# A change to a kernel

A Trainium2 kernel in raw Bass for eight cores. Each change is traced through the code before it is run; then its result is given, and at the end why.

## The inputs

From the reference program:

~~~python
D_MODEL = 1024
BATCH = 8
SEQ = 4096
DEPTH = 4
GRID_W = 64
CTX_LEN = 256
D_FF = 2752
N_MOD = 9
EPS = 1e-6
D_FOURIER = D_MODEL // 2
FOURIER_CH = 128
FOURIER_GROUPS = D_FOURIER // FOURIER_CH
D_SGU = D_MODEL // 2
SGU_CH = 128
SGU_GROUPS = D_SGU // SGU_CH
CHUNK = 128
HEAD_DIM = 128
N_HEADS = D_MODEL // HEAD_DIM
N_KV_HEADS = 2
GROUP = N_HEADS // N_KV_HEADS
ROPE_AXIS_DIM = HEAD_DIM // 2
ROPE_THETA = 10000.0
Q_BLOCK = 128
def setup_inputs(seed: int = 0) -> dict:
    key = jax.random.key(seed)
    ks = jax.random.split(key, 24)
    n_even = (DEPTH + 1) // 2
    n_odd = DEPTH // 2
    def nrm(k, shape, fan_in, s=1.0):
        return s * jax.random.normal(k, shape, jnp.float32) * (fan_in ** -0.5)
    def gain(k, shape):
        return 1.0 + 0.05 * jax.random.normal(k, shape, jnp.float32)
    return {
        "x": jax.random.normal(ks[0], (BATCH, SEQ, D_MODEL), jnp.float32),
        "c": jax.random.normal(ks[1], (BATCH, D_MODEL), jnp.float32),
        "ctx": jax.random.normal(ks[2], (BATCH, CTX_LEN, D_MODEL), jnp.float32),
        "c_ctx": jax.random.normal(ks[3], (D_MODEL,), jnp.float32),
        "w_mod": nrm(ks[4], (DEPTH, D_MODEL, N_MOD * D_MODEL), D_MODEL, 0.5),
        "b_mod": 0.02 * jax.random.normal(ks[5], (DEPTH, N_MOD * D_MODEL), jnp.float32),
        "g_ffn1": gain(ks[6], (DEPTH, D_MODEL)),
        "w_ffn1_gu": nrm(ks[7], (DEPTH, D_MODEL, 2 * D_FF), D_MODEL),
        "w_ffn1_down": nrm(ks[8], (DEPTH, D_FF, D_MODEL), D_FF),
        "g_mix": gain(ks[9], (DEPTH, D_MODEL)),
        "g_ffn2": gain(ks[10], (DEPTH, D_MODEL)),
        "w_ffn2_gu": nrm(ks[11], (DEPTH, D_MODEL, 2 * D_FF), D_MODEL),
        "w_ffn2_down": nrm(ks[12], (DEPTH, D_FF, D_MODEL), D_FF),
        "g_final": gain(ks[13], (D_MODEL,)),
        "w_in_ab": nrm(ks[14], (n_even, D_MODEL, D_FOURIER + 2 * D_SGU), D_MODEL),
        "g_v": gain(ks[15], (n_even, SGU_GROUPS, SGU_CH)),
        "w_s": nrm(ks[16], (n_even, SGU_GROUPS, CHUNK, CHUNK), CHUNK, 0.5),
        "b_s": 1.0 + 0.02 * jax.random.normal(ks[17], (n_even, SGU_GROUPS, CHUNK), jnp.float32),
        "w_out_ab": nrm(ks[18], (n_even, D_FOURIER + D_SGU, D_MODEL), D_FOURIER + D_SGU),
        "w_qkv": nrm(ks[19], (n_odd, D_MODEL, (N_HEADS + 2 * N_KV_HEADS) * HEAD_DIM), D_MODEL),
        "g_q": gain(ks[20], (n_odd, HEAD_DIM)),
        "g_k": gain(ks[21], (n_odd, HEAD_DIM)),
        "w_o": nrm(ks[22], (n_odd, N_HEADS * HEAD_DIM, D_MODEL), N_HEADS * HEAD_DIM),
    }
~~~

## The kernel

This version passes the check below. Parts that the changes do not touch are left out, as marked.

~~~python
import numpy as np
from contextlib import ExitStack
import ml_dtypes
import concourse.bass as bass
import concourse.mybir as mybir
from concourse.bass_utils import run_bass_kernel_spmd
F32 = mybir.dt.float32
BF16 = mybir.dt.bfloat16
AF = mybir.ActivationFunctionType
ALU = mybir.AluOpType
AX = mybir.AxisListType
D = 1024
DFF = 2752
NMOD = 9
EPS = 1e-6
KC = 8
FCH = 22
GRID_W = 64
TC = 256
HD = 128
NH = 8
NKV = 2
class Res:
    __slots__ = ("w", "r")
    def __init__(self):
        self.w = None
        self.r = {}
def mkres(n):
    return [Res() for _ in range(n)]
# ... lines 30 to 32 left out
        self.cnt = 0
class Prog:
    def __init__(self, nc, es):
        self.nc = nc
        self.es = es
        self.eng = {}
        for name, e in (("pe", nc.tensor), ("act", nc.scalar), ("dve", nc.vector),
                        ("pool", nc.gpsimd), ("sp", nc.sync)):
            sem = es.enter_context(nc.semaphore("s_" + name))
            self.eng[name] = dict(e=e, sem=sem, cnt=0, seen={})
# ... lines 43 to 49 left out
    def tile(self, name, shape, dt, off, n, split=False):
        size = (2 if dt == BF16 else 4) * int(np.prod(shape[1:]))
        self.uid += 1
        t = self.nc.alloc_sbuf_tensor_at("%s_a%d" % (name, self.uid), shape, dt, offset=self.base + off)
        lo = self.base + off
        self.where[id(t)] = (t, lo, lo + size)
        res = mkres(n)
        for i, r in enumerate(res):
            if split:
                self._own(r, lo + i * size // n, lo + (i + 1) * size // n)
            else:
                self._own(r, lo, lo + size)
        return t, res, size
# ... lines 63 to 72 left out
    def chan(self, kind="sp"):
        lst = self.ch_kind.setdefault(kind, [])
        idx = self.ch_kidx.get(kind, 0)
        if idx == len(lst):
            sem = self.es.enter_context(self.nc.semaphore("c%s%d" % (kind, idx)))
            c = Chan(sem)
            lst.append(c)
            self.pool_ch.append(c)
        self.ch_kidx[kind] = idx + 1
        return lst[idx]
    def _wait(self, en, ev):
        sem, val, owner = ev
        if owner == en and en == "pe":
            return
        E = self.eng[en]
        k = id(sem)
        if E["seen"].get(k, 0) >= val:
            return
        E["e"].wait_ge(sem, val)
        E["seen"][k] = val
    def _deps(self, en, reads, writes):
# ... lines 94 to 106 left out
        for ev in evs.values():
            self._wait(en, ev)
# ... lines 109 to 116 left out
    def op(self, en, fn, reads=(), writes=()):
        self._deps(en, reads, writes)
        E = self.eng[en]
        ins = fn(E["e"])
        E["cnt"] += 1
        ins.then_inc(E["sem"], 1)
        ev = (E["sem"], E["cnt"], en)
        self._commit(ev, reads, writes)
        return ev
    def dma(self, en, ch, out, in_, reads=(), writes=()):
        self._deps(en, reads, writes)
        E = self.eng[en]
        if ch.cnt:
            self._wait(en, (ch.sem, ch.cnt, None))
        ins = E["e"].dma_start(out=out, in_=in_)
        ch.cnt += 16
        ins.then_inc(ch.sem, 16)
        ev = (ch.sem, ch.cnt, None)
        self._commit(ev, reads, writes)
        return ev
    def barrier(self):
        sp = self.eng["sp"]
        for name, E in self.eng.items():
            if name != "sp" and E["cnt"] > 0:
                self._wait("sp", (E["sem"], E["cnt"], name))
        for c in self.pool_ch:
            if c.cnt:
                self._wait("sp", (c.sem, c.cnt, None))
        sp["cnt"] += 1
        sp["e"].sem_inc(sp["sem"], 1)
        ev = (sp["sem"], sp["cnt"], "sp")
        for name in self.eng:
            if name != "sp":
                self._wait(name, ev)
        for name, E in self.eng.items():
            for n2, E2 in self.eng.items():
                E["seen"][id(E2["sem"])] = E2["cnt"]
            for c in self.pool_ch:
                E["seen"][id(c.sem)] = c.cnt
        self.ch_kidx = {}
class G:
    pass
class Seq:
# ... lines 160 to 163 left out
        self.nt = nt
        self.ntiles = T // nt
        self.half = [mkres(2) for _ in range(self.ntiles)]
    def tile_ap(self, i, c0=0, c1=KC):
        return self.ap[c0 * 128:c1 * 128, i * self.nt:(i + 1) * self.nt].rearrange(
            "(k p) t -> p k t", p=128)
_UID = [0]
SKIP = set()
def sb(es, nc, name, shape, dt):
# ... lines 173 to 324 stand in the diff
        P.op("act", lambda e, c=c, s=s: e.activation(out=sq[s][:, :nt], in_=xt[:, c, :nt], func=AF.Square),
             reads=[R_x[c]], writes=[R_sq[s]])
        P.op("pe", lambda e, c=c, s=s: e.matmul(g.ps[bank][:, :nt], lhsT=g.ones_dm[:, :], rhs=sq[s][:, :nt],
                                                start=(c == 0), stop=(c == KC - 1)),
             reads=[R_sq[s]], writes=[g.Rps[bank]])
    P.op("act", lambda e: e.activation(out=sd[:, :nt], in_=g.ps[bank][:, :nt], func=AF.Ln, bias=g.eps_t[:, 0:1],
                                       scale=1.0), reads=[g.Rps[bank]], writes=[R_sd])
    P.op("act", lambda e: e.activation(out=rstd[:, :nt], in_=sd[:, :nt], func=AF.Exp, scale=-0.5),
         reads=[R_sd], writes=[R_rstd])
def emit_modnorm(P, g, l, n, s, xt, R_x, nt, hT, hoff, R_h, W):
    emit_norm_stats(P, g, xt, R_x, nt, W["sq"], W["R_sq"], W["bank"], W["rstd"], W["R_rstd"], W["sd"], W["R_sd"])
    for c in range(KC):
        ts = c % 2
# ... lines 338 to 347 stand in the diff
    W["R_sq"] = mkres(2)
    W["t"] = [sb(es, nc, "nt%d" % i, [128, 512], F32) for i in range(2)]
    W["R_t"] = mkres(2)
# ... lines 351 to 356 left out
def final_phase(P, g, seq, dst):
    nc = P.nc
    L = g.L
    with ExitStack() as es:
        xt = [sb(es, nc, "fxt%d" % i, [128, KC, 512], F32) for i in range(2)]
        R_x = [mkres(KC) for _ in range(2)]
# ... lines 363 to 372 left out
        ch_o = [P.chan(), P.chan()]
        nt = seq.nt
        oc = 0
        for i in range(seq.ntiles):
            sx = i % 2
            yf, R_yf = yfs[sx], R_yfs[sx]
            rstd, R_rstd, sd, R_sd = rstds[sx], R_rstds[sx], sds[sx], R_sds[sx]
            P.dma("sp", ch_x[sx], xt[sx][:, :, :nt], seq.tile_ap(i), reads=seq.half[i], writes=R_x[sx])
            emit_norm_stats(P, g, xt[sx], R_x[sx], nt, sq, R_sq, 0, rstd, R_rstd, sd, R_sd)
# ... lines 382 to 388 stand in the diff
                for h in range(2):
                    q = qq * 2 + h
                    for c in range(KC):
                        bank = 1 + h * 2 + c // 4
                        P.op("pe", lambda e, c=c, q=q, bank=bank: e.transpose(
                            out=g.ps[bank][:, (c % 4) * 128:(c % 4 + 1) * 128], in_=yf[:, c, q * 128:(q + 1) * 128],
                            identity=g.ident[:, :]), reads=[R_yf[c]], writes=[g.Rps[bank]])
# ... lines 396 to 408 left out
        P.barrier()
# ... lines 410 to 422 left out
    sq, R_sq, bank = W["sq"], W["R_sq"], W["bank"]
# ... lines 424 to 432 left out
        def f(c=c):
            sq_op(c)
            if c >= 1:
                st_op(c - 1)
# ... lines 437 to 439 left out
def norm_fin(P, g, nt, W):
    bank = W["bank"]
    P.op("act", lambda e: e.activation(out=W["sd"][:, :nt], in_=g.ps[bank][:, :nt], func=AF.Ln, bias=g.eps_t[:, 0:1],
                                       scale=1.0), reads=[g.Rps[bank]], writes=[W["R_sd"]])
    P.op("act", lambda e: e.activation(out=W["rstd"][:, :nt], in_=W["sd"][:, :nt], func=AF.Exp, scale=-0.5),
         reads=[W["R_sd"]], writes=[W["R_rstd"]])
def norm_apply_thunks(P, g, l, n, s, xt, R_x, nt, hT, hoff, R_h, W):
    def f(c):
        ts = c % 2
# ... lines 449 to 462 stand in the diff
        for i in range(ns):
            tl = [(seqx, 2 * i, 0), (seqx, 2 * i + 1, 1)]
            if i == ns - 1 and seqc is not None:
                tl.append((seqc, 0, 2))
            supers.append((jb, tl))
    NS = len(supers)
    o = [0]
    def at(name, shape, dt, n, split=False):
        t, r, sz = P.tile("f_" + name, shape, dt, o[0], n, split)
        o[0] += sz
        return t, r
    act, _ = at("act", [128, FCH, 1024], BF16, 1)
# ... lines 475 to 478 left out
    hT, _ = at("hT", [128, KC, 1024], BF16, 1)
    R_h = [mkres(KC) for _ in range(3)]
# ... lines 481 to 484 left out
    xt, R_x = [], []
# ... lines 486 to 504 left out
    rstd, R_rstd = at("rstd", [128, 512], F32, 1)
    R_rstd = R_rstd[0]
    actc, R_actc = at("actc", [128, FCH * 256], BF16, 1)
    R_actc = R_actc[0]
    hTc, _ = at("hTc", [128, KC, 256], BF16, 1)
    for r in R_h[2]:
        P.inherit(r, hTc)
    xc = actc[:, 0:4096].bitcast(F32).rearrange("p (k t) -> p k t", k=KC)
    actcv = actc[:, :].rearrange("p (f t) -> p f t", f=FCH)
    W = dict(sq=sq, R_sq=R_sq, t=sg, R_t=R_sg, rstd=rstd, R_rstd=R_rstd, sd=rstd, R_sd=R_rstd, bank=0)
    ch_x = [[P.chan(), P.chan()] for _ in range(3)]
    ch_st = [[P.chan(), P.chan()] for _ in range(3)]
# ... lines 517 to 523 stand in the diff
            return
        wts = jobs[supers[q // FCH][0]][2]
        l_ = jobs[supers[q // FCH][0]][0]
# ... lines 527 to 533 left out
        l_, n_, wts = jobs[jb][:3]
        P.dma("pool", ch_wd[q], wd[:, q, :, :], wts[2][l_, q, :, :].rearrange("p (f d) -> p f d", f=FCH),
              writes=[R_wd[q]])
    def load_half(tile, slot, hf):
        seq, ti, kind = tile
        c0 = hf * 4
        P.dma("sp", ch_x[slot][hf], xt[slot][:, c0:c0 + 4, :seq.nt], seq.tile_ap(ti, c0, c0 + 4),
              reads=[seq.half[ti][hf]], writes=R_x[slot][c0:c0 + 4])
    def store_half(tile, slot, hf):
        seq, ti, kind = tile
        c0 = hf * 4
        P.dma("sp", ch_st[slot][hf], seq.tile_ap(ti, c0, c0 + 4), xt[slot][:, c0:c0 + 4, :seq.nt],
                   reads=R_x[slot][c0:c0 + 4], writes=[seq.half[ti][hf]])
# ... lines 547 to 551 left out
        seq, ti, kind = tile
        l_, n_ = jobs[jb][:2]
        x_, Rx_ = src_of(tile, slot)
        nt = seq.nt
        hh, off = h_of(kind)
# ... lines 557 to 580 left out
        seq, ti, kind = tile
        nt = seq.nt
# ... lines 583 to 587 left out
        hh, off = h_of(kind)
# ... lines 589 to 603 left out
    def phase_b(tile, slot, jb, side, mid=None):
        seq, ti, kind = tile
        l_, n_ = jobs[jb][:2]
        nt = seq.nt
        side = sorted(side, key=lambda x: x[0])
        pos = 0
        si = 0
        for dch in range(KC):
            ob = 5 + st["o"] % 2
            st["o"] += 1
            for f in range(FCH):
# ... lines 615 to 623 left out
                while si < len(side) and side[si][0] <= pos:
                    side[si][1]()
                    si += 1
# ... lines 627 to 633 stand in the diff
                    mid(dch // 4)
        while si < len(side):
            side[si][1]()
# ... lines 637 to 646 stand in the diff
        for _, f in sorted(norm_side(supers[0][1][i], i, 0, 0, 2, 40, 1), key=lambda x: x[0]):
            f()
    pend_wd = [(0, q) for q in range(4)]
    cur = [0, 1, 2]
# ... lines 651 to 656 stand in the diff
        hasc = len(tl) == 3
        s0, s1, s2 = cur
        if hasc and si == 0:
# ... lines 660 to 690 stand in the diff
            side0 = norm_side(nx[1][0], s2, nx[0], 40 if hasc else 8, 10, 140 if hasc else 120, 4)
            if len(nx[1]) == 3:
                side1 = norm_side(nx[1][2], None, nx[0], 2, 4, 44, 3)
# ... lines 694 to 704 stand in the diff
    nc = P.nc
    j = l // 2
    T = seqx.T
    nh = T // 256
    ntx = seqx.ntiles
    with ExitStack() as es:
# ... lines 711 to 713 left out
        brow = sb(es, nc, "e_brow", [1, 512], F32)
# ... lines 715 to 723 left out
        chw = P.chan("pool")
        chs = P.chan()
# ... lines 726 to 772 left out
            def load(i):
                seq, ti, kind = tiles[i]
                P.dma("sp", ch_x[i % 2], xt[i % 2][:, :, :seq.nt], seq.tile_ap(ti), reads=seq.half[ti], writes=R_x[i % 2])
# ... lines 776 to 871 left out
        P.barrier()
        wout = sb(es, nc, "e_wout", [128, KC, D], BF16)
        R_w = Res()
        chw = P.chan("pool")
# ... lines 876 to 954 left out
            P.dma("sp", ch_x[i % 2], xt[i % 2][:, :, :seq.nt], seq.tile_ap(ti), reads=seq.half[ti], writes=R_x[i % 2])
# ... lines 956 to 975 left out
        P.barrier()
        es4.close()
        xt = [sb(es, nc, "e_xt%d" % i, [128, KC, 512], F32) for i in range(2)]
        R_x = [mkres(KC) for _ in range(2)]
# ... lines 980 to 983 left out
        for i, (seq, ti) in enumerate(ptiles):
# ... lines 985 to 988 left out
            for dch in range(KC):
                ob = 7 if dch % 2 == 0 else 0
                for k in range(KC):
                    src, R = (fT, R_f[seq.s][k]) if k < 4 else (sgu, R_sgu[rs])
                    P.op("pe", lambda e: e.matmul(
                        g.ps[ob][:, :nt], lhsT=wout[:, k, dch * 128:(dch + 1) * 128], rhs=src[:, k % 4, col:col + nt],
                        start=(k == 0), stop=(k == KC - 1)), reads=[R_w, R], writes=[g.Rps[ob]])
# ... lines 996 to 1002 stand in the diff
        P.barrier()
def odd_mixer(P, g, l, seqx, seqc, last):
    nc = P.nc
    j = l // 2
    T = seqx.T
# ... lines 1008 to 1010 left out
    with ExitStack() as es:
# ... lines 1012 to 1017 left out
        with ExitStack() as es2:
# ... lines 1019 to 1048 left out
                return hs
            def head_finish(gcol, hs, nt, rope, sx, dst_ap, Rdst):
                bank = 2 + hs
                P.op("act", lambda e: e.activation(out=hsq[hs][:, :nt], in_=g.ps[bank][:, :nt], func=AF.Square),
# ... lines 1053 to 1063 stand in the diff
                rbank = 6 + hs
                if rope:
                    P.op("pe", lambda e: e.matmul(g.ps[rbank][:, :nt], lhsT=g.rotm[:, :], rhs=t1b[hs][:, :nt],
                                                  start=True, stop=True), reads=[R_t1b[hs]], writes=[g.Rps[rbank]])
# ... lines 1068 to 1092 left out
                P.dma("sp", ch_x, xt[:, :, :nt], seq.tile_ap(ti), reads=seq.half[ti], writes=R_x)
# ... lines 1094 to 1114 left out
        P.barrier()
        with ExitStack() as es2:
# ... lines 1117 to 1144 left out
                P.dma("sp", ch_x[sx], xt[sx][:, :, :seq.nt], seq.tile_ap(ti), reads=seq.half[ti], writes=R_x[sx])
# ... lines 1146 to 1245 left out
            def proj_out(idx, dch):
                seq, ti = qtiles[idx]
                nt = seq.nt
                sx = idx % 2
# ... lines 1250 to 1256 stand in the diff
                        load_x(idx + 2)
            pend = []
            def proj_thunks(idx):
# ... lines 1260 to 1306 left out
        P.barrier()
def build_program(T, L=4, debug_stream=False):
    nc = bass.Bass("TRN2", target_bir_lowering=False)
    g = G()
    g.L = L
    n_even = (L + 1) // 2
    n_odd = max(L // 2, 1)
    def din(name, shape, dt=F32):
# ... lines 1315 to 1328 stand in the diff
                din("w_ffn2_down", [L, 4, 128, FCH * 256]))
    g.d_win = din("w_in_ab", [n_even, D, 1536])
    g.d_gv = din("g_v", [n_even, 4, 128])
    g.d_ws = din("w_s", [n_even, 4, 128, 128])
# ... lines 1333 to 1340 stand in the diff
    g.d_dftc = din("k_dftc", [3, 128, 128])
    nbe = (T // 4 + 1 + EVB - 1) // EVB
    g.d_dfte = din("k_dfte", [nbe, 2, 128, T // 256, EVB], BF16)
# ... lines 1344 to 1352 left out
    with ExitStack() as es:
        P = Prog(nc, es)
        g.psum = es.enter_context(nc.psum_tensor("ps", [128, 8, 512], F32))
# ... lines 1356 to 1387 stand in the diff
            if even:
                if "even" not in SKIP:
                    even_mixer(P, g, l, seqx, seqc)
            else:
                if "odd" not in SKIP:
                    odd_mixer(P, g, l, seqx, seqc, last)
# ... lines 1394 to 1400 stand in the diff
            P.dma("sp", chd, dbg_c[:, :], cT[:, :], reads=[r for h in seqc.half for r in h], writes=[g.R_out])
        final_phase(P, g, seqx, y)
    return nc
# ... lines 1404 to 1418 left out
    cc, sc_ = dft(128, 128 ** -0.5)
# ... lines 1420 to 1429 left out
    c2, s2 = dft(TC, TC ** -0.5)
    k["k_dftctx"] = np.stack([c2.astype(np.float32), s2.astype(np.float32)]).astype(bf)
    rows = T // GRID_W
# ... lines 1433 to 1438 left out
    k["k_rope"] = np.stack([np.cos(full).T, np.sin(full).T]).astype(np.float32)
    return k
_CACHE = {}
# ... lines 1442 to 1462 stand in the diff
        gu = f(inputs[nm + "_gu"])[:L].reshape(L, KC, 128, 2, DFF)
        nf = FCH - 1
        shared[nm + "_gu"] = np.ascontiguousarray(
# ... lines 1466 to 1472 left out
    n_even = (L + 1) // 2
    n_odd = max(L // 2, 1)
    for nm in ("w_in_ab", "g_v", "w_s", "b_s", "w_out_ab"):
# ... lines 1476 to 1483 stand in the diff
    c = f(inputs["c"])
    maps = []
    for b in range(B):
# ... lines 1487 to 1493 stand in the diff
    x = np.asarray(inputs["x"])
    B, T, _ = x.shape
    L = 4
# ... lines 1497 to 1504 left out
~~~

## The check

Each version is built for the chip and then run in the instruction-level simulator with its race detector on. The run must end, and the outputs must be finite and agree with the reference within bounds. A version can fail by a data race, a semaphore race, a deadlock, NaN or inf, wrong values, a read of memory that it has not written, or a refusal by the build. The simulator fills memory that was never written with NaN and refuses most reads of bytes that still belong to an earlier tile.

## Change 1, to the kernel above

~~~diff
--- before.py
+++ after.py
@@ -173,152 +173,119 @@
     _UID[0] += 1
     return es.enter_context(nc.sbuf_tensor("%s_%d" % (name, _UID[0]), shape, dt))
 def prologue(P, g):
-    nc = P.nc
     L = g.L
-    R_c = Res()
-    P.op("dve", lambda e: e.memset(g.ones_dm[:, :], 1.0 / D), writes=[R_c])
-    P.op("dve", lambda e: e.memset(g.ones_hd[:, :], 1.0 / HD), writes=[R_c])
-    P.op("dve", lambda e: e.memset(g.ones_1[:, :], 1.0), writes=[R_c])
-    P.op("dve", lambda e: e.memset(g.one11[:, :], 1.0), writes=[R_c])
-    P.op("dve", lambda e: e.memset(g.ones_b[:, :], 1.0), writes=[R_c])
-    P.op("dve", lambda e: e.memset(g.ones_q[:, :], 0.0), writes=[R_c])
-    P.op("dve", lambda e: e.memset(g.ones_q[:, 0:1], 1.0), writes=[R_c])
-    ch = P.chan()
-    P.dma("sp", ch, g.ident[:, :], g.d_ident[:, :], writes=[R_c])
-    P.dma("sp", ch, g.rotm_f[:, :], g.d_rot[:, :], writes=[R_c])
-    P.dma("sp", ch, g.dftc_f[:, :, :], g.d_dftc.rearrange("a p n -> p a n"), writes=[R_c])
-    P.op("dve", lambda e: e.tensor_copy(out=g.rotm[:, :], in_=g.rotm_f[:, :]), reads=[R_c], writes=[R_c])
-    P.op("dve", lambda e: e.tensor_copy(out=g.dftc[:, :, :], in_=g.dftc_f[:, :, :]), reads=[R_c], writes=[R_c])
-    with ExitStack() as es:
-        crow = sb(es, nc, "crow", [1, 2, D], F32)
-        grow = sb(es, nc, "grow", [1, 3 * L + 1, D], F32)
-        qkrow = sb(es, nc, "qkrow", [1, 4, HD], F32)
-        brow = sb(es, nc, "brow", [1, NMOD * D], F32)
-        R_brow = Res()
-        ch_b = P.chan()
-        sc = sb(es, nc, "sc", [128, KC, 2], F32)
-        NP = 9
-        PW = NMOD * D // NP
-        wm = [sb(es, nc, "wm%d" % i, [128, KC, PW], BF16) for i in range(2)]
-        scb = sb(es, nc, "scb", [128, KC, 2], BF16)
-        R_rows = Res()
-        ch2 = P.chan()
-        P.dma("sp", ch2, crow[0:1, 0, :], g.d_c[0:1, :], writes=[R_rows])
-        P.dma("sp", ch2, crow[0:1, 1, :], g.d_cctx[0:1, :], writes=[R_rows])
-        for n, dt_ in enumerate((g.d_gffn1, g.d_gmix, g.d_gffn2)):
-            P.dma("sp", ch2, grow[0:1, n * L:(n + 1) * L, :], dt_[0:1, :, :], writes=[R_rows])
-        P.dma("sp", ch2, grow[0:1, 3 * L, :], g.d_gfinal[0:1, :], writes=[R_rows])
-        n_odd = max(L // 2, 1)
-        P.op("dve", lambda e: e.memset(qkrow[0:1, :, :], 1.0), writes=[R_rows])
-        P.dma("sp", ch2, qkrow[0:1, 0:n_odd, :], g.d_gq[0:1, :, :], writes=[R_rows])
-        P.dma("sp", ch2, qkrow[0:1, 2:2 + n_odd, :], g.d_gk[0:1, :, :], writes=[R_rows])
-        ps = g.ps
-        Rp = g.Rps
-        for k in range(KC):
-            for s in range(2):
-                P.op("pe", lambda e, k=k, s=s: e.matmul(ps[0][:, 2 * k + s:2 * k + s + 1],
-                                                       lhsT=crow[0:1, s, k * 128:(k + 1) * 128],
-                                                       rhs=g.one11[0:1, 0:1], start=True, stop=True),
-                     reads=[R_rows, R_c], writes=[Rp[0]])
-        R_sc = Res()
-        P.op("act", lambda e: e.activation(out=sc[:, :, :].rearrange("p k s -> p (k s)"), in_=ps[0][:, 0:16],
-                                           func=AF.Silu), reads=[Rp[0]], writes=[R_sc])
-        P.op("dve", lambda e: e.tensor_copy(out=scb[:, :, :], in_=sc[:, :, :]), reads=[R_sc], writes=[R_sc])
-        ng = 3 * L + 1
-        for n in range(ng):
-            for k in range(KC):
-                P.op("pe", lambda e, n=n, k=k: e.matmul(ps[1][:, n * KC + k:n * KC + k + 1],
-                                                       lhsT=grow[0:1, n, k * 128:(k + 1) * 128],
-                                                       rhs=g.one11[0:1, 0:1], start=True, stop=True),
-                     reads=[R_rows, R_c], writes=[Rp[1]])
-        for n in range(4):
-            P.op("pe", lambda e, n=n: e.matmul(ps[1][:, ng * KC + n:ng * KC + n + 1],
-                                               lhsT=qkrow[0:1, n, :], rhs=g.one11[0:1, 0:1],
-                                               start=True, stop=True),
-                 reads=[R_rows, R_c], writes=[Rp[1]])
-        P.op("dve", lambda e: e.tensor_copy(out=g.gT[:, :, :].rearrange("p n k -> p (n k)"),
-                                            in_=ps[1][:, 0:ng * KC]), reads=[Rp[1]], writes=[g.R_mods])
-        P.op("dve", lambda e: e.tensor_copy(out=g.gqk[:, 0:4], in_=ps[1][:, ng * KC:ng * KC + 4]),
-             reads=[Rp[1]], writes=[g.R_mods])
-        P.op("dve", lambda e: e.tensor_scalar(out=g.gqk[:, 4:6], in0=g.gqk[:, 0:2], scalar1=float(HD) ** -0.5,
-                                              scalar2=None, op0=ALU.mult), reads=[g.R_mods], writes=[g.R_mods])
-        R_wm = mkres(2)
-        chw = [P.chan("pool"), P.chan("pool")]
-        pi = 0
-        for l in range(L):
-            P.dma("sp", ch_b, brow[0:1, :], g.d_bmod[0:1, l, :], writes=[R_brow])
-            for pc in range(NP):
-                slot = pi % 2
-                P.dma("pool", chw[slot], wm[slot][:, :, :],
-                      g.d_wmod[l, :, pc * PW:(pc + 1) * PW].rearrange("(k p) n -> p k n", p=128),
-                      writes=[R_wm[slot]])
-                bank = 2 + slot
-                for cc in range(PW // 128):
-                    gc = pc * (PW // 128) + cc
-                    for k in range(KC):
-                        P.op("pe", lambda e, k=k, cc=cc, slot=slot, bank=bank: e.matmul(
-                            ps[bank][:, 2 * cc:2 * cc + 2], lhsT=wm[slot][:, k, cc * 128:(cc + 1) * 128],
-                            rhs=scb[:, k, :], start=(k == 0), stop=False),
-                            reads=[R_wm[slot], R_sc], writes=[Rp[bank]])
-                    P.op("pe", lambda e, cc=cc, gc=gc, l=l, bank=bank: e.matmul(
-                        ps[bank][:, 2 * cc:2 * cc + 2], lhsT=brow[0:1, gc * 128:(gc + 1) * 128],
-                        rhs=g.one11[0:1, 0:2], start=False, stop=True),
-                        reads=[R_brow, R_c], writes=[Rp[bank]])
-                nch = PW // 128
-                P.op("dve", lambda e, l=l, pc=pc, bank=bank, nch=nch: e.tensor_copy(
-                    out=g.mods[:, l, pc * nch:(pc + 1) * nch, :].rearrange("p c s -> p (c s)"),
-                    in_=ps[bank][:, 0:2 * nch]), reads=[Rp[bank]], writes=[g.R_mods])
-                pi += 1
-        for l in range(L):
-            for n in range(3):
-                sh_i, sc_i, gt_i = 3 * n, 3 * n + 1, 3 * n + 2
-                P.op("dve", lambda e, l=l, n=n, sc_i=sc_i: e.tensor_scalar(
-                    out=g.GS[:, l, n, :, :], in0=g.mods[:, l, sc_i * KC:(sc_i + 1) * KC, :], scalar1=1.0,
-                    scalar2=None, op0=ALU.add), reads=[g.R_mods], writes=[g.R_mods])
-                P.op("dve", lambda e, l=l, n=n: e.tensor_tensor(
-                    out=g.GS[:, l, n, :, :], in0=g.GS[:, l, n, :, :],
-                    in1=g.gT[:, n * L + l, :].unsqueeze(2).broadcast_to([128, KC, 2]), op=ALU.mult),
-                    reads=[g.R_mods], writes=[g.R_mods])
-                P.op("dve", lambda e, l=l, n=n, gt_i=gt_i: e.tensor_scalar(
-                    out=g.GT[:, l, n, :, :], in0=g.mods[:, l, gt_i * KC:(gt_i + 1) * KC, :],
-                    scalar1=(1.0 if n == 1 else 0.5), scalar2=None, op0=ALU.mult),
-                    reads=[g.R_mods], writes=[g.R_mods])
-        P.barrier()
+    Rc = Res()
+    nr = L * 9 * KC
+    nb = (nr + 127) // 128
+    n_odd = max(L // 2, 1)
+    ng = 3 * L + 1
+    o = [0]
+    def at(name, shape, dt, n=1, split=False):
+        t, r, sz = P.tile("p_" + name, shape, dt, o[0], n, split)
+        o[0] += sz
+        return t, r
+    rows, R_rows = at("rows", [128, 128], F32, 9)
+    brow, R_brow = at("brow", [128, nb, 128], F32, nb, True)
+    rotf, R_rot = at("rotf", [128, 128], F32)
+    dftf, R_df = at("dftf", [128, 3, 128], F32)
+    wm0, R_wm0 = at("wm0", [128, 3, KC, KC * 128], BF16, 3, True)
+    R_id = Res()
+    P.op("dve", lambda e: e.memset(rows[:, :], 0.0), writes=R_rows)
+    P.op("dve", lambda e: e.memset(brow[:, nb - 1, :], 0.0), writes=[R_brow[nb - 1]])
+    P.dma("sp", P.chan(), g.ident[:, :], g.d_ident[:, :], writes=[R_id])
+    for i in range(3):
+        P.dma("pool", P.chan("pool"), wm0[:, i, :, :], g.d_wmod[0, i * KC:(i + 1) * KC, :, :].rearrange("c p n -> p c n"),
+              writes=[R_wm0[i]])
+    r0 = 0
+    ri = 0
+    for src, cnt in ((g.d_c, KC), (g.d_cctx, KC), (g.d_gffn1, L * KC), (g.d_gmix, L * KC), (g.d_gffn2, L * KC),
+                     (g.d_gfinal, KC), (g.d_gq, n_odd), (g.d_gk, n_odd)):
+        if ri == 6:
+            rq = r0
+        if ri == 7:
+            r0 = rq + 2
+        P.dma("sp", P.chan(), rows[r0:r0 + cnt, :], src[:, :], reads=[], writes=[R_rows[ri]])
+        r0 += cnt
+        ri += 1
+    for b in range(nb):
+        w = min(128, nr - b * 128)
+        P.dma("sp", P.chan(), brow[0:w, b, :], g.d_bmod[b * 128:b * 128 + w, :], writes=[R_brow[b]])
+    P.dma("sp", P.chan(), rotf[:, :], g.d_rot[:, :], writes=R_rot)
+    P.dma("sp", P.chan(), dftf[:, :, :], g.d_dftc.rearrange("a p n -> p a n"), writes=R_df)
+    for t, v in ((g.ones_dm, 1.0 / D), (g.ones_hd, 1.0 / HD), (g.ones_b, 1.0), (g.ones_q, 0.0)):
+        P.op("dve", lambda e: e.memset(t[:, :], v), writes=[Rc])
+    P.op("dve", lambda e: e.memset(g.ones_q[:, 0:1], 1.0), writes=[Rc])
+    P.op("pe", lambda e: e.transpose(out=g.ps[5][:, 0:128], in_=rows[:, :], identity=g.ident[:, :]),
+         reads=R_rows + [R_id], writes=[g.Rps[5]])
+    P.op("act", lambda e: e.activation(out=g.scb[:, :, :], in_=g.ps[5][:, 0:16].rearrange("p (s k) -> p s k", s=2),
+                                       func=AF.Silu), reads=[], writes=[g.R_scb, g.Rps[5]])
+    P.op("dve", lambda e: e.tensor_copy(out=g.gT[:, :, :].rearrange("p n k -> p (n k)"),
+                                        in_=g.ps[5][:, 16:16 + ng * KC]), reads=[g.Rps[5]], writes=[g.R_gT])
+    P.op("dve", lambda e: e.tensor_copy(out=g.gqk[:, 0:4], in_=g.ps[5][:, rq:rq + 4]), reads=[g.Rps[5]], writes=[g.R_gT])
+    P.op("dve", lambda e: e.tensor_scalar(out=g.gqk[:, 4:6], in0=g.gqk[:, 0:2], scalar1=float(HD) ** -0.5,
+                                          scalar2=None, op0=ALU.mult), reads=[g.R_gT], writes=[g.R_gT])
+    for b in range(nb):
+        P.op("pe", lambda e: e.transpose(out=g.ps[6][:, b * 128:(b + 1) * 128], in_=brow[:, b, :],
+                                         identity=g.ident[:, :]), reads=[R_brow[b], R_id], writes=[g.Rps[6]])
+    P.op("dve", lambda e: e.tensor_copy(out=g.bT[:, 0:nr], in_=g.ps[6][:, 0:nr]), reads=[g.Rps[6]], writes=[g.R_gT])
+    for ch in range(3 * KC):
+        mods_chunk(P, g, 0, ch, wm0[:, ch // KC, ch % KC, :], R_wm0[ch // KC])
+    P.op("dve", lambda e: e.tensor_copy(out=g.rotm[:, :], in_=rotf[:, :]), reads=R_rot, writes=[Rc])
+    P.op("dve", lambda e: e.tensor_copy(out=g.dftc[:, :, :], in_=dftf[:, :, :]), reads=R_df, writes=[Rc])
+    for en in ("pe", "act"):
+        P._wait(en, Rc.w)
+def mods_chunk(P, g, l, ch, wm, R_wm):
+    i = ch // KC
+    hb = i % 2
+    c0 = hb * 16 + (ch % KC) * 2
+    for k in range(KC):
+        P.op("pe", lambda e: e.matmul(g.ps[7][:, c0:c0 + 2], lhsT=wm[:, k * 128:(k + 1) * 128], rhs=g.scb[:, :, k],
+                                      start=(k == 0), stop=(k == KC - 1)), reads=[R_wm, g.R_scb], writes=[g.Rps[7]])
+    if ch % KC == KC - 1:
+        n = i // 3
+        Rm = g.R_m[l][n]
+        md = g.mods[:, l, i * KC:(i + 1) * KC, :]
+        P.op("dve", lambda e: e.tensor_tensor(
+            out=md, in0=g.ps[7][:, hb * 16:hb * 16 + 16].rearrange("p (c s) -> p c s", s=2),
+            in1=g.bT[:, l * 72 + i * KC:l * 72 + (i + 1) * KC].unsqueeze(2).broadcast_to([128, KC, 2]), op=ALU.add),
+            reads=[g.Rps[7], g.R_gT], writes=[Rm])
+        if i % 3 == 1:
+            P.op("dve", lambda e: e.scalar_tensor_tensor(
+                out=g.GS[:, l, n, :, :], in0=md, scalar=1.0,
+                in1=g.gT[:, n * g.L + l, :].unsqueeze(2).broadcast_to([128, KC, 2]), op0=ALU.add, op1=ALU.mult),
+                reads=[Rm, g.R_gT], writes=[Rm])
+        if i % 3 == 2:
+            P.op("dve", lambda e: e.tensor_scalar(
+                out=g.GT[:, l, n, :, :], in0=md, scalar1=(1.0 if n == 1 else 0.5), scalar2=None, op0=ALU.mult),
+                reads=[Rm], writes=[Rm])
+def mods_steps(P, g, items, off):
+    bufs, R, chs = [], [], []
+    for i in range(2):
+        t, r, sz = P.tile("m_wm%d" % i, [128, KC * 128], BF16, off + i * 2048, 1)
+        bufs.append(t)
+        R.append(r[0])
+        chs.append(P.chan("pool"))
+    def load(i):
+        if i < len(items):
+            l, ch = items[i]
+            P.dma("pool", chs[i % 2], bufs[i % 2][:, :], g.d_wmod[l, ch, :, :], writes=[R[i % 2]])
+    out = []
+    for i in range(len(items)):
+        def f(i=i):
+            if i == 0:
+                load(0)
+                load(1)
+                return
+            mods_chunk(P, g, items[i - 1][0], items[i - 1][1], bufs[(i - 1) % 2], R[(i - 1) % 2])
+            load(i + 1)
+        out.append(f)
+    if items:
+        out.append(lambda: mods_chunk(P, g, items[-1][0], items[-1][1], bufs[(len(items) - 1) % 2],
+                                      R[(len(items) - 1) % 2]))
+    return out
 def shift_ap(g, l, n, c, s):
     i = 3 * n
     return g.mods[:, l, i * KC + c, s:s + 1]
-def to_feature_major(P, g, src, seq):
-    nc = P.nc
-    with ExitStack() as es:
-        xin = [sb(es, nc, "xin%d" % i, [128, D], F32) for i in range(3)]
-        xo = [sb(es, nc, "xo%d" % i, [128, KC, 512], F32) for i in range(2)]
-        R_in = mkres(3)
-        R_o = mkres(2)
-        ch_in = [P.chan() for _ in range(3)]
-        ch_o = [P.chan() for _ in range(2)]
-        nq = seq.nt // 128
-        cnt = 0
-        for i in range(seq.ntiles):
-            so = i % 2
-            for q in range(nq):
-                si = cnt % 3
-                cnt += 1
-                r0 = i * seq.nt + q * 128
-                P.dma("sp", ch_in[si], xin[si][:, :], src[r0:r0 + 128, :], writes=[R_in[si]])
-                for c in range(KC):
-                    P.op("pe", lambda e, c=c, q=q, si=si: e.transpose(
-                        out=g.ps[c][:, q * 128:(q + 1) * 128], in_=xin[si][:, c * 128:(c + 1) * 128],
-                        identity=g.ident[:, :]), reads=[R_in[si]], writes=[g.Rps[c]])
-            for c in range(KC):
-                en = "dve" if c % 2 == 0 else "act"
-                if en == "dve":
-                    P.op("dve", lambda e, c=c, so=so: e.tensor_copy(out=xo[so][:, c, :seq.nt], in_=g.ps[c][:, :seq.nt]),
-                         reads=[g.Rps[c]], writes=[R_o[so]])
-                else:
-                    P.op("act", lambda e, c=c, so=so: e.copy(out=xo[so][:, c, :seq.nt], in_=g.ps[c][:, :seq.nt]),
-                         reads=[g.Rps[c]], writes=[R_o[so]])
-            P.dma("sp", ch_o[so], seq.tile_ap(i), xo[so][:, :, :seq.nt], reads=[R_o[so]], writes=seq.half[i])
-        P.barrier()
 def emit_norm_stats(P, g, xt, R_x, nt, sq, R_sq, bank, rstd, R_rstd, sd, R_sd):
     for c in range(KC):
         s = c % 2
@@ -338,10 +305,10 @@
         tb = W["t"][ts]
         P.op("dve", lambda e, c=c, tb=tb: e.scalar_tensor_tensor(
             out=tb[:, :nt], in0=xt[:, c, :nt], scalar=g.GS[:, l, n, c, s:s + 1], in1=W["rstd"][:, :nt],
-            op0=ALU.mult, op1=ALU.mult), reads=[R_x[c], W["R_rstd"], g.R_mods], writes=[W["R_t"][ts]])
+            op0=ALU.mult, op1=ALU.mult), reads=[R_x[c], W["R_rstd"], g.R_m[l][n]], writes=[W["R_t"][ts]])
         P.op("act", lambda e, c=c, tb=tb: e.activation(
             out=hT[:, c, hoff:hoff + nt], in_=tb[:, :nt], func=AF.Identity, bias=shift_ap(g, l, n, c, s),
-            scale=1.0), reads=[W["R_t"][ts], g.R_mods], writes=[R_h[c]])
+            scale=1.0), reads=[W["R_t"][ts], g.R_m[l][n]], writes=[R_h[c]])
 def alloc_norm_work(es, nc, bank, inplace=False):
     W = {}
     W["sq"] = [sb(es, nc, "nsq%d" % i, [128, 512], BF16) for i in range(2)]
@@ -382,7 +349,7 @@
             for c in range(KC):
                 P.op("dve", lambda e, c=c, sx=sx: e.scalar_tensor_tensor(
                     out=yf[:, c, :nt], in0=xt[sx][:, c, :nt], scalar=g.gT[:, 3 * L, c:c + 1], in1=rstd[:, :nt],
-                    op0=ALU.mult, op1=ALU.mult), reads=[R_x[sx][c], R_rstd, g.R_mods], writes=[R_yf[c]])
+                    op0=ALU.mult, op1=ALU.mult), reads=[R_x[sx][c], R_rstd, g.R_gT], writes=[R_yf[c]])
             for qq in range(nt // 256):
                 so = oc % 2
                 oc += 1
@@ -449,14 +416,14 @@
         tb = W["t"][ts]
         P.op("dve", lambda e: e.scalar_tensor_tensor(
             out=tb[:, :nt], in0=xt[:, c, :nt], scalar=g.GS[:, l, n, c, s:s + 1], in1=W["rstd"][:, :nt],
-            op0=ALU.mult, op1=ALU.mult), reads=[R_x[c], W["R_rstd"], g.R_mods], writes=[W["R_t"][ts]])
+            op0=ALU.mult, op1=ALU.mult), reads=[R_x[c], W["R_rstd"], g.R_m[l][n]], writes=[W["R_t"][ts]])
         P.op("act", lambda e: e.activation(
             out=hT[:, c, hoff:hoff + nt], in_=tb[:, :nt], func=AF.Identity, bias=shift_ap(g, l, n, c, s),
-            scale=1.0), reads=[W["R_t"][ts], g.R_mods], writes=[R_h[c]])
+            scale=1.0), reads=[W["R_t"][ts], g.R_m[l][n]], writes=[R_h[c]])
     return [lambda c=c: f(c) for c in range(KC)]
-FR = 5
-def ffn_phase(P, g, jobs):
+def ffn_phase(P, g, jobs, todo=(), raw=None):
     nc = P.nc
+    FR = 4 if raw else 5
     supers = []
     for jb, (l_, n_, wts, seqx, seqc) in enumerate(jobs):
         ns = seqx.ntiles // 2
@@ -517,7 +484,48 @@
     ch_c = P.chan()
     ch_w = [P.chan("pool") for _ in range(FR)]
     ch_wd = [P.chan("pool") for _ in range(4)]
-    st = dict(p=0, o=0)
+    st = dict(p=0, o=0, x=0)
+    if raw:
+        xin, R_xin = [], []
+        for i in range(2):
+            t, r = at("xin%d" % i, [128, 512], F32, 1)
+            xin.append(t)
+            R_xin.append(r[0])
+        ch_in = [P.chan(), P.chan()]
+    bg = mods_steps(P, g, todo, o[0]) if todo else []
+    nbg = (len(bg) + (NS - 1) * FCH - 1) // max((NS - 1) * FCH, 1)
+    def raw_half(tile, dst, Rd, hf, bank):
+        seq, ti, kind = tile
+        src = raw[1] if kind == 2 else raw[0]
+        c0 = hf * 4
+        dmas, moves = [], []
+        for tb in range(seq.nt // 128):
+            s = st["x"] % 2
+            st["x"] += 1
+            def fd(tb=tb, s=s):
+                r0 = ti * seq.nt + tb * 128
+                P.dma("sp", ch_in[s], xin[s][:, :], src[r0:r0 + 128, c0 * 128:c0 * 128 + 512], writes=[R_xin[s]])
+            def fm(tb=tb, s=s):
+                for c in range(4):
+                    P.op("pe", lambda e: e.transpose(out=g.ps[bank][:, c * 128:(c + 1) * 128],
+                                                     in_=xin[s][:, c * 128:(c + 1) * 128], identity=g.ident[:, :]),
+                         reads=[R_xin[s]], writes=[g.Rps[bank]])
+                P.op("dve", lambda e: e.tensor_copy(
+                    out=dst[:, c0:c0 + 4, tb * 128:(tb + 1) * 128],
+                    in_=g.ps[bank][:, :].rearrange("p (c t) -> p c t", c=4)), reads=[g.Rps[bank]], writes=Rd[c0:c0 + 4])
+            dmas.append(fd)
+            moves.append(fm)
+        return dmas, moves
+    def raw_seq(tile, dst, Rd, hfs, bank):
+        dm, mv = [], []
+        for hf in hfs:
+            a, b = raw_half(tile, dst, Rd, hf, bank)
+            dm += a
+            mv += b
+        out = []
+        for i in range(len(dm) + 1):
+            out.append(lambda i=i: ((dm[i]() if i < len(dm) else None), (mv[i - 1]() if i else None)))
+        return out
     P.op("dve", lambda e: e.memset(act[64:128, FCH - 1, :], 0.0), writes=[R_act[FCH - 1][0], R_act[FCH - 1][1]])
     def load_w(q):
         if q >= NS * FCH:
@@ -627,7 +635,7 @@
             P.op("dve", lambda e: e.scalar_tensor_tensor(
                 out=xt[slot][:, dch, :nt], in0=g.ps[ob][:, :nt], scalar=g.GT[:, l_, n_, dch, seq.s:seq.s + 1],
                 in1=xt[slot][:, dch, :nt], op0=ALU.mult, op1=ALU.add),
-                reads=[g.Rps[ob], R_x[slot][dch], g.R_mods], writes=[R_x[slot][dch]])
+                reads=[g.Rps[ob], R_x[slot][dch], g.R_m[l_][n_]], writes=[R_x[slot][dch]])
             if dch % 4 == 3:
                 store_half(tile, slot, dch // 4)
                 if mid is not None:
@@ -637,10 +645,13 @@
             si += 1
     for q in range(3):
         load_w(q)
-    for hf in range(2):
-        load_half(supers[0][1][0], 0, hf)
-    for hf in range(2):
-        load_half(supers[0][1][1], 1, hf)
+    for i in range(2):
+        if raw:
+            for f in raw_seq(supers[0][1][i], xt[i], R_x[i], (0, 1), 5 + i):
+                f()
+        else:
+            for hf in range(2):
+                load_half(supers[0][1][i], i, hf)
     for q in range(3, FR - 1):
         load_w(q)
     for i in range(2):
@@ -651,6 +662,10 @@
     q = 0
     def load_ctx_norm(tl):
         seq = tl[2][0]
+        if raw:
+            for f in raw_seq(tl[2], xc, [R_actc] * KC, (0, 1), 7):
+                f()
+            return
         P.dma("sp", ch_c, xc, seq.tile_ap(0), reads=seq.half[0], writes=[R_actc])
     for si, (jb, tl) in enumerate(supers):
         nx = supers[si + 1] if si + 1 < NS else None
@@ -660,31 +675,45 @@
             load_ctx_norm(tl)
             for _, f in sorted(norm_side(tl[2], None, jb, 0, 2, 40, 1), key=lambda x: x[0]):
                 f()
+        xq = []
         for f in range(FCH):
             load_w(q + FR - 1)
             if pend_wd and f >= 2 and f % 3 == 2:
                 load_wd(*pend_wd.pop(0))
-            if f == 4:
+            if raw and f == 4:
+                if hasc:
+                    xq = raw_seq(tl[2], xt[s2], R_x[s2], (0, 1), 6)
+                elif nx:
+                    xq = raw_seq(nx[1][0], xt[s2], R_x[s2], (0, 1), 6)
+            if raw and xq and f >= 4:
+                xq.pop(0)()
+            if f == 4 and not raw:
                 if hasc:
                     for hf in range(2):
                         load_half(tl[2], s2, hf)
                 elif nx:
                     for hf in range(2):
                         load_half(nx[1][0], s2, hf)
-            for tile in tl:
+            for ti_, tile in enumerate(tl):
                 phase_a(q, tile)
+                if ti_ == 0:
+                    for _ in range(nbg):
+                        if bg:
+                            bg.pop(0)()
             q += 1
         while pend_wd:
             load_wd(*pend_wd.pop(0))
+        while xq:
+            xq.pop(0)()
         if nx and len(nx[1]) == 3:
             load_ctx_norm(nx[1])
         if hasc:
             def mid_c(hf):
-                if nx:
+                if nx and not raw:
                     load_half(nx[1][0], s2, hf)
             phase_b(tl[2], s2, jb, [], mid_c)
         def mid_0(hf):
-            if nx:
+            if nx and not raw:
                 load_half(nx[1][1], s0, hf)
         side0, side1 = [], []
         if nx:
@@ -694,11 +723,17 @@
                 side1 += norm_side(nx[1][1], s0, nx[0], 72, 7, 136, 4)
             else:
                 side1 = norm_side(nx[1][1], s0, nx[0], 20, 12, 132, 4)
+        if nx and raw:
+            x0 = raw_seq(nx[1][1], xt[s0], R_x[s0], (0, 1), 1)
+            side0 += [(96 + 16 * i, f) for i, f in enumerate(x0[:5])]
+            side1 = [(4 + 14 * i, f) for i, f in enumerate(x0[5:])] + [(p + 8, f) for p, f in side1]
         phase_b(tl[0], s0, jb, side0, mid_0)
         phase_b(tl[1], s1, jb, side1)
         cur = [s2, s0, s1]
         if nx and nx[0] != jb:
             pend_wd = [(nx[0], qq) for qq in range(4)]
+    while bg:
+        bg.pop(0)()
     P.barrier()
 EVB = 342
 def even_mixer(P, g, l, seqx, seqc):
@@ -996,7 +1031,7 @@
                 P.op("dve", lambda e: e.scalar_tensor_tensor(
                     out=xt[sx][:, dch, :nt], in0=g.ps[ob][:, :nt], scalar=g.GT[:, l, 1, dch, seq.s:seq.s + 1],
                     in1=xt[sx][:, dch, :nt], op0=ALU.mult, op1=ALU.add),
-                    reads=[g.Rps[ob], R_x[sx][dch], g.R_mods], writes=[R_x[sx][dch]])
+                    reads=[g.Rps[ob], R_x[sx][dch], g.R_m[l][1]], writes=[R_x[sx][dch]])
             P.dma("sp", ch_st[sx], seq.tile_ap(ti), xt[sx][:, :, :nt], reads=R_x[sx], writes=seq.half[ti])
             if i + 2 < len(ptiles):
                 load_x(i + 2)
@@ -1053,11 +1088,11 @@
                      reads=[g.Rps[bank]], writes=[R_hsq[hs]])
                 P.op("act", lambda e: e.activation(out=t1f[hs][:, :nt], in_=g.ps[bank][:, :nt], func=AF.Identity,
                                                    scale=g.gqk[:, gcol:gcol + 1]),
-                     reads=[g.Rps[bank], g.R_mods], writes=[R_t1f[hs]])
+                     reads=[g.Rps[bank], g.R_gT], writes=[R_t1f[hs]])
                 if rope:
                     P.op("act", lambda e: e.activation(out=t1b[hs][:, :nt], in_=g.ps[bank][:, :nt], func=AF.Identity,
                                                        scale=g.gqk[:, gcol:gcol + 1]),
-                         reads=[g.Rps[bank], g.R_mods], writes=[R_t1b[hs]])
+                         reads=[g.Rps[bank], g.R_gT], writes=[R_t1b[hs]])
                 sbank = 4 + hs
                 P.op("pe", lambda e: e.matmul(g.ps[sbank][:, :nt], lhsT=g.ones_hd[:, :], rhs=hsq[hs][:, :nt],
                                               start=True, stop=True), reads=[R_hsq[hs]], writes=[g.Rps[sbank]])
@@ -1250,7 +1285,7 @@
                 P.op("dve", lambda e: e.scalar_tensor_tensor(
                     out=xt[sx][:, dch, :nt], in0=g.ps[PROJ][:, :nt], scalar=g.GT[:, l, 1, dch, seq.s:seq.s + 1],
                     in1=xt[sx][:, dch, :nt], op0=ALU.mult, op1=ALU.add),
-                    reads=[g.Rps[PROJ], R_x[sx][dch], g.R_mods], writes=[R_x[sx][dch]])
+                    reads=[g.Rps[PROJ], R_x[sx][dch], g.R_m[l][1]], writes=[R_x[sx][dch]])
                 if dch == KC - 1:
                     P.dma("sp", ch_st[sx], seq.tile_ap(ti), xt[sx][:, :, :nt], reads=R_x[sx], writes=seq.half[ti])
                     if idx + 2 < len(qtiles):
@@ -1315,14 +1350,14 @@
         return nc.dram_tensor(name, shape, dt, kind="ExternalInput").ap()
     g.d_x = din("x", [T, D])
     g.d_ctx = din("ctx", [TC, D])
-    g.d_c = din("c", [1, D])
-    g.d_cctx = din("c_ctx", [1, D])
-    g.d_wmod = din("w_mod", [L, D, NMOD * D])
-    g.d_bmod = din("b_mod", [1, L, NMOD * D])
-    g.d_gffn1 = din("g_ffn1", [1, L, D])
-    g.d_gmix = din("g_mix", [1, L, D])
-    g.d_gffn2 = din("g_ffn2", [1, L, D])
-    g.d_gfinal = din("g_final", [1, D])
+    g.d_c = din("c", [KC, 128])
+    g.d_cctx = din("c_ctx", [KC, 128])
+    g.d_wmod = din("w_mod", [L, 9 * KC, 128, KC * 128])
+    g.d_bmod = din("b_mod", [L * 9 * KC, 128])
+    g.d_gffn1 = din("g_ffn1", [L * KC, 128])
+    g.d_gmix = din("g_mix", [L * KC, 128])
+    g.d_gffn2 = din("g_ffn2", [L * KC, 128])
+    g.d_gfinal = din("g_final", [KC, 128])
     g.w_ffn1 = (din("w_ffn1_gu", [L, FCH - 1, 128, 2048]), din("w_ffn1_gl", [L, 128, 1024]),
                 din("w_ffn1_down", [L, 4, 128, FCH * 256]))
     g.w_ffn2 = (din("w_ffn2_gu", [L, FCH - 1, 128, 2048]), din("w_ffn2_gl", [L, 128, 1024]),
@@ -1333,8 +1368,8 @@
     g.d_bs = din("b_s", [n_even, 4, 128])
     g.d_wout = din("w_out_ab", [n_even, D, D])
     g.d_wqkv = din("w_qkv", [n_odd, D, 1536])
-    g.d_gq = din("g_q", [1, n_odd, HD])
-    g.d_gk = din("g_k", [1, n_odd, HD])
+    g.d_gq = din("g_q", [n_odd, HD])
+    g.d_gk = din("g_k", [n_odd, HD])
     g.d_wo = din("w_o", [n_odd, D, D])
     g.d_ident = din("k_ident", [128, 128])
     g.d_rot = din("k_rot", [128, 128])
@@ -1356,32 +1391,32 @@
         g.ps = [g.psum[:, i, :] for i in range(8)]
         g.Rps = mkres(8)
         g.R_out = Res()
-        g.R_mods = Res()
+        g.R_gT = Res()
+        g.R_scb = Res()
+        g.R_m = [mkres(3) for _ in range(L)]
         g.ones_dm = sb(es, nc, "ones_dm", [128, 128], BF16)
         g.ones_hd = sb(es, nc, "ones_hd", [128, 128], BF16)
-        g.ones_1 = sb(es, nc, "ones_1", [128, 128], BF16)
-        g.one11 = sb(es, nc, "one11", [1, 2], F32)
         g.ones_b = sb(es, nc, "ones_b", [128, 128], BF16)
         g.ones_q = sb(es, nc, "ones_q", [128, 32], BF16)
         g.eps_t = sb(es, nc, "eps_t", [128, 1], F32)
         g.ident = sb(es, nc, "ident", [128, 128], F32)
-        g.rotm_f = sb(es, nc, "rotm_f", [128, 128], F32)
         g.rotm = sb(es, nc, "rotm", [128, 128], BF16)
-        g.dftc_f = sb(es, nc, "dftc_f", [128, 3, 128], F32)
         g.dftc = sb(es, nc, "dftc", [128, 3, 128], BF16)
         g.mods = sb(es, nc, "mods", [128, L, NMOD * KC, 2], F32)
         g.gT = sb(es, nc, "gT", [128, 3 * L + 1, KC], F32)
+        g.scb = sb(es, nc, "scb", [128, 2, KC], BF16)
+        g.bT = sb(es, nc, "bT", [128, L * 72], F32)
         g.gqk = sb(es, nc, "gqk", [128, 8], F32)
         g.GS = sb(es, nc, "GS", [128, L, 3, KC, 2], F32)
         g.GT = sb(es, nc, "GT", [128, L, 3, KC, 2], F32)
-        P.op("dve", lambda e: e.memset(g.eps_t[:, :], EPS), writes=[g.R_mods])
+        P.op("dve", lambda e: e.memset(g.eps_t[:, :], EPS), writes=[g.R_gT])
         P.base = int(nc.sbuf_base)
         seqx = Seq(xT, T, 0, 512)
         seqc = Seq(cT, TC, 1, 256)
         prologue(P, g)
-        to_feature_major(P, g, g.d_x, seqx)
-        to_feature_major(P, g, g.d_ctx, seqc)
-        ffn_phase(P, g, [(0, 0, g.w_ffn1, seqx, seqc)])
+        todo = [[(0, ch) for ch in range(3 * KC, 9 * KC)],
+                [(ll, ch) for ll in range(1, L) for ch in range(9 * KC)]]
+        ffn_phase(P, g, [(0, 0, g.w_ffn1, seqx, seqc)], todo[0], (g.d_x, g.d_ctx))
         for l in range(L):
             last = l == L - 1
             even = l % 2 == 0
@@ -1394,7 +1429,7 @@
             jobs = [(l, 2, g.w_ffn2, seqx, None if last else seqc)]
             if not last:
                 jobs.append((l + 1, 0, g.w_ffn1, seqx, seqc))
-            ffn_phase(P, g, jobs)
+            ffn_phase(P, g, jobs, todo[1] if l == 0 else [])
         if debug_stream:
             chd = P.chan()
             P.dma("sp", chd, dbg_x[:, :], xT[:, :], reads=[r for h in seqx.half for r in h], writes=[g.R_out])
@@ -1442,21 +1477,23 @@
 def make_in_maps(inputs, T, L, B):
     f = lambda a: np.ascontiguousarray(np.asarray(a, dtype=np.float32))
     shared = {
-        "c_ctx": f(inputs["c_ctx"]).reshape(1, D),
-        "w_mod": f(inputs["w_mod"])[:L],
-        "b_mod": f(inputs["b_mod"])[:L].reshape(1, L, NMOD * D),
-        "g_ffn1": f(inputs["g_ffn1"])[:L].reshape(1, L, D),
-        "g_mix": f(inputs["g_mix"])[:L].reshape(1, L, D),
-        "g_ffn2": f(inputs["g_ffn2"])[:L].reshape(1, L, D),
-        "g_final": f(inputs["g_final"]).reshape(1, D),
+        "c_ctx": f(inputs["c_ctx"]).reshape(KC, 128),
+        "w_mod": np.ascontiguousarray(
+            f(inputs["w_mod"])[:L].reshape(L, KC, 128, 9 * KC, 128).transpose(0, 3, 2, 1, 4)).reshape(
+                L, 9 * KC, 128, KC * 128),
+        "b_mod": f(inputs["b_mod"])[:L].reshape(L * 9 * KC, 128),
+        "g_ffn1": f(inputs["g_ffn1"])[:L].reshape(L * KC, 128),
+        "g_mix": f(inputs["g_mix"])[:L].reshape(L * KC, 128),
+        "g_ffn2": f(inputs["g_ffn2"])[:L].reshape(L * KC, 128),
+        "g_final": f(inputs["g_final"]).reshape(KC, 128),
         "w_in_ab": f(inputs["w_in_ab"]),
         "g_v": f(inputs["g_v"]),
         "w_s": f(inputs["w_s"]),
         "b_s": f(inputs["b_s"]),
         "w_out_ab": f(inputs["w_out_ab"]),
         "w_qkv": f(inputs["w_qkv"]),
-        "g_q": f(inputs["g_q"]).reshape(1, -1, HD),
-        "g_k": f(inputs["g_k"]).reshape(1, -1, HD),
+        "g_q": f(inputs["g_q"]).reshape(-1, HD),
+        "g_k": f(inputs["g_k"]).reshape(-1, HD),
         "w_o": f(inputs["w_o"]),
     }
     for nm in ("w_ffn1", "w_ffn2"):
@@ -1476,8 +1513,8 @@
         shared[nm] = shared[nm][:n_even]
     for nm in ("w_qkv", "w_o"):
         shared[nm] = shared[nm][:n_odd]
-    shared["g_q"] = shared["g_q"][:, :n_odd]
-    shared["g_k"] = shared["g_k"][:, :n_odd]
+    shared["g_q"] = shared["g_q"][:n_odd]
+    shared["g_k"] = shared["g_k"][:n_odd]
     shared.update(host_constants(T))
     x = f(inputs["x"])
     ctx = f(inputs["ctx"])
@@ -1487,7 +1524,7 @@
         m = dict(shared)
         m["x"] = x[b]
         m["ctx"] = ctx[b]
-        m["c"] = c[b].reshape(1, D)
+        m["c"] = c[b].reshape(KC, 128)
         maps.append(m)
     return maps
 def kernel(**inputs):
~~~

### Trace

1. Hunks in order.
- H1: new `prologue` on `P.tile` arena tiles (`rows`, `brow`, `rotf`, `dftf`, `wm0`), banks 5, 6, 7, one channel per DMA, closing barrier removed. Adds `mods_chunk` (bank 7) and `mods_steps`. Removes `to_feature_major` with its barriers.
- H2 to H4: `g.R_mods` becomes `g.R_m[l][n]` or `g.R_gT`; `ffn_phase(todo, raw)`; `FR` is 4 when raw.
- H5: `xin[0..1]`, `ch_in`, `bg`, `nbg`, `raw_half`, `raw_seq`.
- H6 to H10: raw loads replace `load_half` (banks 5, 6, 7, 6, 1); `bg` thunks run inside phase A.
- H11 to H13: resource renames in the mixers.
- H14 to H17: DRAM shapes, new `scb` and `bT`, `todo` lists.
- H18 to H20: host reshapes.

2. Layout of `rows`, L=4. c takes rows 0-7, c_ctx 8-15, the three gains 16-63 in steps of 16... count: `L * KC` = 32 rows each, so g_ffn1 16-47, g_mix 48-79, g_ffn2 80-111, g_final 112-119. Then `rq`=120, g_q 120-121, g_k 122-123. `gT` reads columns 16 to 16+13·8=120, index `n*L+l` matching the order. `gqk` reads 120-123. Rows 124-127 come from the memset. `brow`: nr=288, nb=3, last block 32 rows over a memset. `bT` index `l*72 + i*KC` fits the `[L*72,128]` reshape. All indices agree.

3. Weights. The host makes `w_mod[l, ch, p, k*128+j]` = W[k·128+p, ch·128+j]. `lhsT=wm[:, k*128:(k+1)*128]` is therefore K-block k, and `scb[:, :, k]` is silu of c and c_ctx at k·128+p. The fp32 to bf16 loads issue from `"pool"`; the Trainium skill, DMA: Bandwidth & Descriptors, ties casting DMAs to GpSimd, so the queue is right. `md` has one PSUM input only.

4. Bank 5 in the prologue. The Silu carries `writes=[g.R_scb, g.Rps[5]]`, so it waits on the transpose, and the two DVE copies with `reads=[g.Rps[5]]` wait on it. ACT and DVE never share the bank.

5. Do bank 7 groups interleave? Each `mods_chunk` emits its eight matmuls together, `start=(k == 0)` to `stop`, on two columns. The Trainium skill, PSUM — Partial Sum Buffer, states that a first matmul clears bits over the bank but keeps data, so finished chunks survive until the add at `ch % KC == KC - 1`. A foreign writer of bank 7 inside an eight-chunk group would destroy columns 0-31.
First phase: 54 items, 55 thunks, NS=4, `nbg` = (55+65)//66 = 1. The thunks end at q=54, in super 2. `load_ctx_norm` writes all of bank 7, but runs under `nx and len(nx[1]) == 3`, after the 22 steps of super 2 (q=65), when `bg` is empty. Second phase: 216 items, 217 thunks, NS=8, `nbg` = (217+153)//154 = 2, no raw loads. Phase B uses banks 5, 6. The banks of `phase_a` are left out.

6. `mods_steps` slots. f0 loads items 0, 1. f1 consumes item 0 from slot 0, then loads item 2 into slot 0 with `writes=[R[0]]`, after the matmul reads. The last thunk consumes item 53 from slot 1. Layer 1, n=0 is complete at thunk 24 (q=12), long before job 1's first norm in super 3. Writes precede reads in emission order.

7. Waits lost with the prologue barrier. Ones, `rotm`, `dftc`: `P._wait(en, Rc.w)` for PE and ACT covers them. `eps_t` is the first DVE instruction and `Rc.w` is a later DVE count; DVE is strict FIFO, so ACT's `bias=g.eps_t` is covered. `ident`: PE waited on `R_id` at its first transpose, and `raw_half` transposes come later on PE. Channels: `ch_kidx` is not reset, so the FFN gets fresh semaphores, about 14 SP and 3 pool more, against the 256 on the core, of which some are reserved.
Arena: FFN tiles start at offset 0 over the prologue tiles with no barrier. `wm0` spans 4096 to 53248 (512+1536+512+1536 before it, 49152 long). `act` covers 0-45056 and the following tiles cover the rest of `wm0`. Ordering rests on `_own` and `inherit`, which are left out, as are the lines that inherit `R_act` and `R_h[0..1]`. The printed `P.inherit(r, hTc)` shows the mechanism exists.

8. `xin` rotation. Slots are fixed when `raw_half` is called. Thunk i emits DMA i, then move i-1. DMA i+2 into the same slot is emitted after move i, so `writes=[R_xin[s]]` orders it. Each list has an even length (8 or 4 DMAs). Do two lists overlap?
`xq` is drained by `while xq` before phase B. `load_ctx_norm` runs all five thunks at once, then `x0` is created. `x0[:5]` ends with DMA 4 issued and move 3 done; `x0[5:]` continues with DMA 5 and move 4. No raw list runs between them. No slot is overwritten before its move.

9. `x0` against phase B on slot s0. Phase B makes 8·22=176 steps. Move 0 is `x0[1]` at position 112 and writes chunks 0-3 of `xt[s0]`. `store_half` of chunks 0-3 is emitted after dch=3, position 88, so `writes=Rd[0:4]` waits for that store. Moves 0-3 sit at 112, 128, 144, 160, all on chunks 0-3. Moves 4-7 write chunks 4-7 from `side1` at 4, 18, 32, 46, after phase B of tl[0] stored them. Residual data is not overwritten early.

10. Does the norm of s0 read chunks 4-7 too early? Non-context case: start 20, step 12, shifted by 8: 28, 40, 52, 64, 76. If thunk c sits at start+c·step, chunks 0-3 are complete since 160 of the previous pass, and chunk 4 at 76 follows move 7 at 46. Context case: 80 onward, later still. `norm_side` is left out.

11. Bank 1 in phase B. `x0` transposes use bank 1 under `g.Rps[1]`; norm statistics use `bank=0`, outputs 5, 6. A phase A reader of bank 1 is tracked by the same resource. `xq` uses bank 6, whose group is emitted whole per move and read by DVE before phase B's `writes=[g.Rps[ob]]` (line left out).

12. Context tile. `xc` is 4096 bf16 = 2048 fp32 = 8×256; moves fill `[c0:c0+4, tb*128]` for two halves and two blocks, all of it. `xt[s2]` is filled for columns 0-255 by five thunks at f=4..8. With raw, the last super holds the context, so `nx` is None and `mid_c` loses nothing. `xT` and `cT` are first written by `store_half`, before the mixer, behind the barrier.

13. Space. Raw adds 4096 for `xin` and 4096 for `m_wm`, and drops one weight slot (2048 bf16 = 4096 bytes). Fixed tiles lose 256+8+512+1536 = 2312 and gain 32+1152 = 1184. The second phase keeps FR=5 and adds 4096. Net growth is about 3 KiB in both; the total cannot be formed from the printed lines.

14. Weighing. Indices, slot rotation and PSUM grouping close on printed lines. Open items rest on omitted code: inheritance across the removed barrier, bank use in `phase_a`, and space margin. The riskiest new access with a printed closure is move 0 of `x0` into `xt[s0]`, ordered by `writes=Rd[c0:c0 + 4]` behind `store_half` with `reads=R_x[slot][c0:c0 + 4]`. No printed line leads to a failure. The forecast is a pass, with a data race on the arena as the first alternative and a space refusal second.

Verdict before the run: it passes the check (chance of passing: 57 in 100).

### Result

The version passed the check. It also gave the right result on a Trainium2 chip.

## Why change 1 passed

A near version failed with a data race:

~~~text
PsumBankConflict: PSUM bank conflict (core 0): DVE READ(ps) and the earlier Activation READ(ps) both use PSUM bank 5, partitions 0-31, and nothing orders them: the earlier instruction is Activation instruction #1 and engine DVE is only synchronized with Activation instructions through #0.
Prior Instruction I-91 : ACT Activation out=[dt.bfloat16@scb_11_set:[[16, 128], [1, 16]]] in=[dt.float32@ps_set+2560:[[4096, 128], [1, 16]], 0, 1, 0] func=ActivationFunctionType.Silu  update:S[s_act]++1
Current Instruction I-93 : DVE TensorCopy out=[dt.float32@gT_10_set:[[104, 128], [1, 104]]] in=[dt.float32@ps_set+2576:[[4096, 128], [1, 104]]]  update:S[s_dve]++1
~~~

From that version to this one (the hunks that bear on the fault; 4 others are left out):

~~~diff
--- before.py
+++ after.py
@@ -219,5 +219,5 @@
          reads=R_rows + [R_id], writes=[g.Rps[5]])
     P.op("act", lambda e: e.activation(out=g.scb[:, :, :], in_=g.ps[5][:, 0:16].rearrange("p (s k) -> p s k", s=2),
-                                       func=AF.Silu), reads=[g.Rps[5]], writes=[g.R_scb])
+                                       func=AF.Silu), reads=[], writes=[g.R_scb, g.Rps[5]])
     P.op("dve", lambda e: e.tensor_copy(out=g.gT[:, :, :].rearrange("p n k -> p (n k)"),
                                         in_=g.ps[5][:, 16:16 + ng * KC]), reads=[g.Rps[5]], writes=[g.R_gT])
~~~

The most exposed place is bank 5 in the new `prologue`. One transpose fills it, then two engines read it: the Silu takes columns 0-15 on ACT, and the `gT` copy takes columns 16-119 (104 columns) on DVE.

The Trainium skill, PSUM — Partial Sum Buffer, states that two engines on one bank and quadrant at once collide, read against read included and at disjoint columns too. The message applies the same rule, so the two agree.

In the near version the Silu had `reads=[g.Rps[5]], writes=[g.R_scb]`. Both instructions were readers, so the copy waited only on the transpose. The message names this pair: I-91, the Silu into `scb_11_set`, and I-93, the copy into `gT_10_set`, with DVE synchronized with Activation only "through #0".

This version declares `reads=[], writes=[g.R_scb, g.Rps[5]]`. The Silu becomes the last writer of `g.Rps[5]`, so each DVE copy with `reads=[g.Rps[5]]` waits for its `s_act` increment. The body of `_deps` is left out, but the two runs agree with this reading. The `prologue` before the change had no such pair: the Silu read `ps[0]` and the copies read `ps[1]`. The right result on the chip comes from a separate run; no chip run of the near version is shown.

The trace in hindsight. The forecast was right. Step 4 decided it: it quoted `writes=[g.R_scb, g.Rps[5]]` and derived the ACT-then-DVE order on bank 5, which is what the near version lacked. Step 14 ranked the `x0` move as the riskiest access instead.

Steps 5 and 6 miscount the first phase: `range(3 * KC, 9 * KC)` gives 48 items, not 54, so there are 49 thunks, which end at q=48, and the last one consumes item 47, still from slot 1. `nbg` stays 1 and q=48 is still in super 2, so the conclusions of both steps hold.

Steps 5, 7, 10, 11 and 13 rested on left-out lines: the banks of `phase_a`, `_own` and `inherit`, `norm_side`, phase B's matmul lines, and the space total. The pass settles these for the check: no arena race across the removed barrier, no early norm read of chunks 4-7, no foreign write into bank 7, and no space refusal.

To carry over. When a change packs several results into one PSUM bank and lets ScalarE and VectorE both read it, check that a wait orders the two readers, since a tracker that orders only reads against writes leaves them free. Disjoint columns of the same bank and quadrant do not make the pair safe.
